# A change to a kernel

A Trainium2 kernel in raw Bass for eight cores. Each change is traced through the code before it is run; then its result is given, and at the end why.

## The inputs

From the reference program:

~~~python
D_MODEL = 1024
BATCH = 1
SEQ = 2048
DEPTH = 1
CHUNK = 64
Q_BLOCK = 128
EPS = 1e-6
FOX_HEADS = 8
FOX_HD = 64
FOX_W = FOX_HEADS * FOX_HD
MLA_HEADS = 8
MLA_NOPE = 64
MLA_ROPE = 32
MLA_V = 64
Q_LORA = 256
KV_LORA = 128
ROPE_THETA = 10000.0
MLA_W = MLA_HEADS * MLA_V
MIX_W = FOX_W + MLA_W
IN_SIZES = (FOX_W, FOX_W, FOX_W, FOX_HEADS, Q_LORA, KV_LORA, MLA_ROPE)
IN_COLS = int(sum(IN_SIZES))
IN_SPLITS = [int(s) for s in np.cumsum(IN_SIZES)[:-1]]
D_FF = 4 * D_MODEL
kernel_name = "hymba_fox_mla_sqrelu_block"
_drawn_inputs = setup_inputs
def setup_inputs(seed: int = 0) -> dict:
    key = jax.random.key(seed)
    ks = jax.random.split(key, 16)
    L = DEPTH
    def w(k, shape, fan_in):
        return jax.random.normal(k, shape, jnp.float32) * fan_in ** -0.5
    def gain(k, shape):
        return 1.0 + 0.05 * jax.random.normal(k, shape, jnp.float32)
    return {
        "x": jax.random.normal(ks[0], (BATCH, SEQ, D_MODEL), jnp.float32),
        "g_mix": gain(ks[1], (L, D_MODEL)),
        "w_in": w(ks[2], (L, D_MODEL, IN_COLS), D_MODEL),
        "b_f": 3.0 + 0.5 * jax.random.normal(ks[3], (L, FOX_HEADS), jnp.float32),
        "g_q": gain(ks[4], (L, Q_LORA)),
        "w_q_up": w(ks[5], (L, Q_LORA, MLA_HEADS * (MLA_NOPE + MLA_ROPE)), Q_LORA),
        "g_kv": gain(ks[6], (L, KV_LORA)),
        "w_kv_up": w(ks[7], (L, KV_LORA, MLA_HEADS * (MLA_NOPE + MLA_V)), KV_LORA),
        "w_o": w(ks[8], (L, MIX_W, D_MODEL), MIX_W),
        "g_mlp": gain(ks[9], (L, D_MODEL)),
        "w_ff1": w(ks[10], (L, D_MODEL, D_FF), D_MODEL),
        "w_ff2": w(ks[11], (L, D_FF, D_MODEL), D_FF),
        "g_final": gain(ks[12], (D_MODEL,)),
    }
def setup_inputs(seed=0):
    import zlib
    import numpy as np
    out = dict(_drawn_inputs(seed))
    spreads = {}
    factors = {'g_mix': 2.825, 'g_q': 8.0, 'g_kv': 8.0, 'g_mlp': 4.827}
    for name, (base, spread) in spreads.items():
        noise = np.random.default_rng([zlib.crc32(name.encode()), seed]).standard_normal(out[name].shape)
        drawn = base * np.exp(spread * noise) if base else spread * noise
        out[name] = __import__('jax').numpy.asarray(drawn.astype(out[name].dtype))
    for name, factor in factors.items():
        out[name] = (out[name] * factor).astype(out[name].dtype)
    return out
~~~

## The kernel

This version passes the check below. Parts that the changes do not touch are left out, as marked.

~~~python
from contextlib import ExitStack
from dataclasses import dataclass
from typing import Any
import numpy as np
import concourse.bass as bass
from concourse import mybir
F32 = mybir.dt.float32
F32R = mybir.dt.float32r
BF16 = mybir.dt.bfloat16
ALU = mybir.AluOpType
ACT = mybir.ActivationFunctionType
AX_X = mybir.AxisListType.X
CORES = 8
P = 128
SEQ, D_MODEL, D_FF = 2048, 1024, 4096
HEADS, HD = 8, 64
ROPE = 32
MLA_K = HD + ROPE
CHUNK = 64
# ... lines 20 to 22 left out
KC = D_MODEL // P
OWN = SEQ // CORES
BT = 256
BLOCKS = 1 + SEQ // BT
KT = SEQ // P
STEP = P // CORES
HALF = 512
# ... lines 30 to 57 left out
def cols(i, size):
    return slice(i * size, (i + 1) * size)
# ... lines 60 to 96 left out
def project(nc, ctx, block, io, keep, feat, v_dram, aug, fixed):
    sb, sem = makers(nc, ctx, "p")
    QTR = 4
# ... lines 100 to 136 left out
    gains, lat_gains = sb("gains", [P, KC]), sb("lat_gains", [P, 3])
    ones, junk = sb("ones", [P, P]), raw_rest[:, 2 * W_HEADS + 4 * BT:2 * W_HEADS + 4 * BT + P]
    ident, trig_q = keep["ident"], keep["trig_q"]
# ... lines 140 to 149 left out
    nq, ql_n = sums_home[:, 0:4, :], sb("ql_n", [P, 2, OWN])
# ... lines 151 to 172 left out
    def rope_raw(r):
        first = 4 * (r // 2) + r % 2
        return keep["q_raw"][2 * ROPE:3 * ROPE, first:first + 3:2, :]
# ... lines 176 to 182 left out
    def acts(n, c, tokens=slice(0, BT)):
        return act_hi[:, n % 2, c, tokens], act_lo[:, n % 2, c, tokens]
    def weights(c, first, width):
        return wk_hi[:, c, first:first + width], wk_lo[:, c, first:first + width]
    def v_part(n, t, c):
        return product(v_ps[t][:, :, :].rearrange("p a c -> p (a c)"), acts(n, c, cols(t, P)), wv[c], c == 0, c == KC - 1)
    def values(n, t):
        return nc.scalar.activation(v_stage[t], by_head(v_ps[t]), ACT.Identity, scale=rstd_t[:, n, t:t + 1]
# ... lines 191 to 195 left out
    def _(sp):
# ... lines 197 to 217 left out
        sp.dma_start(gains[:, :], io["gain_mix"]).then_inc(gains_landed, 16)
        consts = [(fixed, io["fixed_rows"]), (ident[:, :], io["ident"]), (trig_q[:, :], io["trig_q"]),
# ... lines 220 to 260 left out
    def _(pool):
        def add(out, a, b):
            return nc.gpsimd.tensor_tensor(out, a, b, ALU.add)
        def add_squares(n):
            first = QTR * n
            pool.wait_ge(squared, first + 2)
            if n > 0:
                pool.wait_ge(summed, first)
            add(lanes[:, :, :], square[:, 0], square[:, 1]).then_inc(summed, 1)
            for q in range(2, QTR):
                pool.wait_ge(squared, first + q + 1)
                pool.wait_ge(summed, first + q - 1)
                add(lanes[:, :, :], lanes[:, :, :], square[:, q % 2]).then_inc(summed, 1)
            pool.wait_ge(summed, first + QTR - 1)
# ... lines 275 to 289 left out
    def _(act):
# ... lines 291 to 300 left out
        def high_weight(i):
# ... lines 302 to 308 left out
            else:
                if i == 2 * KC - SHARED:
                    act.wait_ge(q_chunk_done, KC)
                nc.scalar.activation(wv[i - KC][0], w_raw[i % RAW][:, W_KEYS:W_KV], ACT.Identity,
                                     scale=gains[:, i - KC:i - KC + 1])
                dst, width = wk_hi[:, i - KC, :], W_KEYS
            c = i % KC
            nc.scalar.activation(dst, w_raw[i % RAW][:, 0:width], ACT.Identity, scale=gains[:, c:c + 1]
# ... lines 317 to 338 left out
        def gates(n):
# ... lines 340 to 344 left out
            steps = ((gate_z, gate[rows, n % 2, :], ACT.Identity, 1.0, bias[rows, :]),
# ... lines 346 to 348 left out
            for k, (dst, src, func, scale, add) in enumerate(steps):
                op = nc.scalar.activation(dst[rows, :], src, func, scale=scale, bias=add)
# ... lines 351 to 396 left out
    def _(dve):
# ... lines 398 to 406 left out
        def low_weight(i):
# ... lines 408 to 411 left out
            else:
                hi, lo, width = wk_hi[:, c, :], wk_lo[:, c, :], W_KEYS
                nc.vector.scalar_tensor_tensor(wv[c][1], w_raw[i % RAW][:, W_KEYS:W_KV], gains[:, c:c + 1],
                                               wv[c][0].bitcast(F32), ALU.mult, ALU.subtract)
            nc.vector.scalar_tensor_tensor(lo, w_raw[i % RAW][:, 0:width], gains[:, c:c + 1], hi.bitcast(F32),
# ... lines 417 to 442 left out
        def by_token(n):
            if n == 1:
                dve.wait_ge(const_landed, 16 * 7)
            for t in range(2):
                op = nc.vector.tensor_tensor_reduce(junk[:, :], rstd[:, n % 2, cols(t, P)], ident[:, :], 1.0, 0.0,
# ... lines 448 to 484 left out
        def rotate(r):
            b, odd = divmod(r, 2)
# ... lines 487 to 595 left out
    def _(pe):
        def k_part(n, m, c, shared=False):
            return product(k_ps[m // 2][:, m % 2, :], weights(c, COL_K + m * P, P), acts(n, c),
                           c == 0 and not (shared and m % 2), c == KC - 1, shared)
        def lm_part(n, i, c, shared=False):
            out = lm_ps[:, 0, :] if i == 0 else lm_ps[0:MISC, 1, :]
            w = weights(c, COL_LAT, KV_LORA) if i == 0 else weights(c, COL_MISC, MISC)
            return product(out, w, acts(n, c), c == 0 and not (shared and i), c == KC - 1, shared)
# ... lines 604 to 630 left out
        for c in range(KC):
            pe.wait_ge(w_ready, c + 1)
            pe.wait_ge(x_ready, c // XC + 1)
            for m in range(W_Q // P):
                last = product(q_ps[m // 2][:, m % 2, :], [w[c % Q_SLOTS][:, cols(m, P)] for w in wq], acts(0, c),
# ... lines 636 to 712 left out
UNIT = 4
UNITS = KT // UNIT
MAX_CHUNKS = [(1, 0, None), (1, 1, None), (1, 2, 0), (1, 3, HALF), (0, 0, 0), (0, 1, HALF)]
def fox(nc, ctx, block, io, keep, p, feat, v_dram, aug, fixed):
    sb, sem = makers(nc, ctx, "f")
    NU = HEADS * UNITS
# ... lines 719 to 737 left out
    PAIR = HALF // OWN
    def of_head(q, h):
        return q[:, h // PAIR, cols(h % PAIR, OWN)]
    def of_heads(q, first, count):
        return q[:, first // PAIR:(first + count) // PAIR, :]
# ... lines 743 to 754 left out
    mask, ident, ident_b = keep["fox_mask"], keep["ident"], keep["ident_b"]
# ... lines 756 to 773 left out
    before = [("max", 0, k) for k in range(6)] + [("row", 0, 0)]
    beside = {(h, u): [] for h in range(HEADS) for u in range(UNITS)}
    for h in range(HEADS):
        if 0 < h < HEADS - 1:
            beside[h, 0] += [("max", h + 1, k) for k in range(3, 6)]
            beside[h, 1] += [("row", h + 1, 0)]
        elif h == 0:
            beside[0, 0] += [("max", 1, k) for k in range(6)]
            beside[0, 1] += [("row", 1, 0)]
        lat_max = [("lat_max", h, k) for k in range(6)]
        if h + 1 < HEADS:
            beside[h, 1] += lat_max[:3]
            beside[h, 2] += lat_max[3:] + [("lat_turn", h, 0)]
        else:
            beside[h, 0] += lat_max[:3]
            beside[h, 1] += lat_max[3:]
            beside[h, 2] += [("lat_turn", h, 0)]
        if h + 2 < HEADS:
            beside[h, 3] += [("max", h + 2, k) for k in range(3)]
        if h == HEADS - 1:
            beside[h, 3] += [("lat_row", h // 2, 0)]
        elif h and h % 2 == 0:
            beside[h, 1] = [("lat_row", h // 2 - 1, 0)] + beside[h, 1]
    order = before + [x for part in beside.values() for x in part]
# ... lines 798 to 808 left out
    def first_col(u):
        return min(UNIT * STEP * u, OWN - NARROW)
    @block.sync
    def _(sp):
        def by_chunk(rows):
            return rows.rearrange("p (c n) -> p c n", c=CHUNKS)
        def load_keys(h):
            if h >= 2:
                sp.wait_ge(scored, UNITS * (h - 1))
# ... lines 818 to 820 left out
        def load_low_keys(h):
            if h >= 2:
                sp.wait_ge(scored, UNITS * (h - 1))
# ... lines 824 to 869 left out
        for h in range(2, HEADS):
            load_keys(h)
            load_low_keys(h)
            sp.wait_ge(weighed, UNITS * (h - 1))
# ... lines 874 to 914 left out
    def _(act):
# ... lines 916 to 919 left out
        def copy_output(h):
            act.wait_ge(weighed, UNITS * (h + 1))
# ... lines 922 to 924 left out
            nc.scalar.activation(o_raw[rows:rows + HD, h // 2, :], o_ps[0:HD, h % 2, 0:OWN], ACT.Copy)
            for k in range(HD // ONES):
                last = nc.scalar.activation(sums[rows + k * ONES:rows + (k + 1) * ONES, h // 2, :],
                                            o_ps[HD:HD + ONES, h % 2, 0:OWN], ACT.Copy)
            last.then_inc(o_read, 1)
        def exponentials(i):
            h, u = divmod(i, UNITS)
# ... lines 932 to 934 left out
            seen = slice(UNIT * STEP * u, OWN)
# ... lines 936 to 956 left out
        for b in range(2):
            act.wait_ge(p.plain_done, b + 1)
            nc.scalar.activation(p.nq[:, cols(b, 2), :], p.plain_ps[b][:, :, :], ACT.Copy, scale=MLA_K ** -0.5
                                 ).then_inc(p.plain_high, 1)
        repeat_keys(0)
        nc.scalar.activation(warm[:, :], ident[:, 0:1], ACT.Exp)
# ... lines 963 to 972 left out
        for i in range(NU):
            h, u = divmod(i, UNITS)
            if i + 2 < NU:
# ... lines 976 to 981 left out
            if u == UNITS - 1 and h + 2 < HEADS:
# ... lines 983 to 985 left out
    def _(dve):
# ... lines 987 to 991 left out
        def read(x):
# ... lines 993 to 1019 left out
            elif kind == "row":
                nc.vector.tensor_copy(of_head(qa_all, h)[ROW_M:ROW_M + 1], src[0:1, 0:OWN]).then_inc(x_read, 1)
# ... lines 1022 to 1024 left out
            else:
                part, low_half = divmod(h, 2)
# ... lines 1027 to 1042 left out
        for i in range(NU):
            for x in beside[divmod(i, UNITS)]:
                read(x)
    @block.tensor
    def _(pe):
        def score_chunk(x):
            kind, h, k = x
            i = INDEX[x]
            if i >= 2:
                pe.wait_ge(x_read, i - 1)
            if i == len(before):
                pe.wait_ge(abs_ready, 2)
            out = x_bank(i)
            if kind == "max":
                if k == 0:
                    pe.wait_ge(k_landed[h % 2], 32 * (h // 2 + 1))
                    if h < 2:
                        pe.wait_ge(one_landed[h], 16)
                    if h == 0:
                        pe.wait_ge(minus_landed, 16)
                    if h % GROUP == 0:
                        pe.wait_ge(q_high, h // GROUP + 1)
                t, c, _ = MAX_CHUNKS[k]
                last = nc.tensor.matmul(out, of_head(qa_all, h)[0:ROWS, cols(t, P)], keys_hi[h % 2][0:ROWS, c, :],
                                        start=True, stop=True)
            elif kind == "lat_max":
                t, c, _ = MAX_CHUNKS[k]
                if h % GROUP == 0 and k == 0:
                    pe.wait_ge(abs_high, h // GROUP + 1)
                    pe.wait_ge(qr_high, h // GROUP + 1)
                    pe.wait_ge(qr_ready, h // GROUP + 1)
                nc.tensor.matmul(out, qabs_hi[:, h, cols(t, P)], lat_hi[:, cols(c, HALF)], start=True, stop=False)
                last = nc.tensor.matmul(out, qr[0:3 * ROPE, h, cols(t, P)], krs[0:3 * ROPE, cols(c, HALF)],
                                        start=False, stop=True)
            elif kind == "row":
                pe.wait_ge(max_done, h + 1)
                for t in range(2):
                    last = nc.tensor.transpose(out[0:1, cols(t, P)], neg_max[:, h % 2, t:t + 1], ident[:, :])
            elif kind == "lat_row":
                pe.wait_ge(x_read, INDEX["lat_max", 2 * h + 1, 5] + 2)
                for k in range(4):
                    last = nc.tensor.transpose(out[0:1, cols(k, P)], neg_lat[:, 2 * h + k // 2, k % 2:k % 2 + 1], ident[:, :])
            else:
                part, low_half = divmod(h, 2)
                for t in range(4):
                    src = (lat_hi, lat_lo)[low_half][:, cols(4 * part + t, P)].bitcast(F32)
                    last = nc.tensor.transpose(out[:, cols(t, P)], src, ident[:, :])
            last.then_inc(x_scored, 1)
        def tile_of(i, b):
            return s_bank(i)[:, b // 2, cols(b % 2, OWN)]
        def scores(i):
            h, u = divmod(i, UNITS)
# ... lines 1095 to 1120 left out
            last.then_inc(scored, 1)
        def weigh(i, b):
            h, u = divmod(i, UNITS)
            s, j = h % 2, UNIT * u + b
            lo = min(STEP * j, OWN - FEWEST)
            if b == 0:
                if u == 0:
                    if h == 0:
                        pe.wait_ge(v_front_landed, 32)
                    elif h % 2:
                        pe.wait_ge(v_landed[1], 16 * (h // 2 + 1))
                    else:
                        pe.wait_ge(v_landed[0], 16 + 32 * (h // 2))
                    if h < 2:
                        pe.wait_ge(ones_set, h + 1)
                    if h == 1:
                        pe.wait_ge(p.rope_in, 4)
                    if h >= 2:
                        pe.wait_ge(o_read, h - 1)
                if i == UNITS - 1:
                    pe.wait_ge(v_landed[0], 16)
                pe.wait_ge(exped, i + 1)
            last = nc.tensor.matmul(o_ps[0:HD + ONES, s, lo:OWN], value_tile(s, j), e_full[i % E_SLOTS][:, b, lo:],
                                    start=j == 0, stop=j == KT - 1)
            if b == UNIT - 1:
                last.then_inc(weighed, 1)
        def absorb_heads(heads):
            for h in heads:
                g, k = divmod(h, GROUP)
                rows, out = cols(h % 2, HD), absorbed(g)[:, h % 2, k // 2, :]
                last = nc.tensor.matmul(out, keep["absorb_raw"][rows, h // 2, :], p.nq[rows, h // 2, :], start=True, stop=True)
                if k == GROUP - 1:
                    last.then_inc(abs_done, 1)
        maxima, row = before[:-1], before[-1]
        pe.wait_ge(p.v_read, 2 * (LAST - 1))
        for c in range(KC):
            last = p.value_part(LAST, 1, c)
            if c == KC - 1:
                last.then_inc(p.v_done, 1)
            k = c - (KC - len(maxima))
            if k == 0:
                pe.wait_ge(p.lm_read, LAST)
                pe.wait_ge(p.var_done, p.lat_summed)
            if k >= 0:
                score_chunk(maxima[k])
        pe.wait_ge(p.plain_high, 2)
        pe.wait_ge(p.absorb_landed, 16)
        absorb_heads(range(GROUP))
        score_chunk(row)
        pe.wait_ge(p.v_read, 2 * LAST)
        pe.wait_ge(p.rope_in, 2)
        absorb_heads(range(GROUP, HEADS))
# ... lines 1173 to 1181 stand in the diff
                weigh(i, b)
def latent(nc, io, keep, o_hi, o_lo):
    with ExitStack() as ctx:
        sb, sem = makers(nc, ctx, "m")
        GROUP = 4
        GROUPS = HEADS // GROUP
        NU = GROUPS * KT
        SLOTS = 4
        PER = KT // 2
        lats, turned = (keep["lat_hi"], keep["lat_lo"]), keep["latt"]
        krs, qabs, qr = keep["krs"], (keep["qabs_hi"], keep["qabs_lo"]), keep["qr"]
        MIN_COLS = NARROW // GROUP
        SUM_LAG = 1
        SPLIT_AT = range(KT - 2 * W_SPLIT, KT)
        w_hi, w_lo = keep["w_first_hi"], keep["w_first_lo"]
        FOX_AT = 8
        e_full = sb("e_full", [P, SLOTS, 2, HALF])
        o_sb, inv = sb("o", [P, 2, HALF]), sb("inv", [P, HALF])
        added_up = sb("added_up", [P, GROUPS, 2, HALF])
        ol = keep["ol"]
        wv_raw = sb("wv_raw", [P, HEADS, P])
        wv = [keep["wv_hi"], keep["wv_lo"]]
        mask, ident_b = keep["lat_mask"], keep["ident_b"]
        ones = keep["ones"]
        s_ps = keep["psum"][:, 0:4, :].rearrange("p (a b) c -> p a b c", a=2)
        o_ps, m_ps = keep["psum"][:, 4:6, :], keep["psum"][:, 6:8, :]
        wv_landed, ones_set = sem("wv_landed"), sem("ones_set")
        scored, exped, weighed = sem("scored"), sem("exped"), sem("weighed")
        cleared, added, summed = sem("cleared"), sem("added"), sem("summed")
        copied, normed, dve_step = sem("copied"), sem("normed"), sem("dve_step")
        weights_landed, w_high = sem("weights_landed"), sem("w_high")
        wv_high, wv_ready, fox_normed, fox_high, fox_ready = (sem("wv_high"), sem("wv_ready"), sem("fox_normed"),
                                                               sem("fox_high"), sem("fox_ready"))
        def pieces(j):
            own = j % PER * STEP
            lo = min(own, P - MIN_COLS)
            diagonal = (0, j // PER, lo, own + CHUNK // CORES - lo)
            return [diagonal, (1, 1, 0, 0)] if j < PER else [diagonal]
        with nc.Block() as block:
            @block.sync
            def _(sp):
                sp.dma_start(wv_raw[:, :, :], io["w_v_up"]).then_inc(wv_landed, 16)
                for t in range(W_RAW):
                    sp.dma_start(keep["w_raw"][:, t, :], io["w_o"][t]).then_inc(weights_landed, 16)
                sp.wait_ge(weights_landed, 16 * W_RAW)
            @block.gpsimd
            def _(pool):
                pool.wait_ge(wv_high, 1)
                nc.gpsimd.tensor_tensor(wv[1][:, :, :], wv_raw[:, :, :], wv[0][:, :, :].bitcast(F32), ALU.subtract
                                        ).then_inc(wv_ready, 1)
                pool.wait_ge(fox_high, 1)
                nc.gpsimd.tensor_tensor(o_lo[:, 0:4, :], keep["q_raw"][:, 0:4, :], o_hi[:, 0:4, :].bitcast(F32),
                                        ALU.subtract).then_inc(fox_ready, 1)
            @block.scalar
            def _(act):
# ... lines 1237 to 1254 left out
                for i in range(NU):
                    g, j = divmod(i, KT)
                    if i + 2 < NU:
# ... lines 1258 to 1266 left out
                    if j % PER == PER - 1 and i + 1 < NU:
                        copy_output(g, j // PER)
            @block.vector
            def _(dve):
# ... lines 1271 to 1274 left out
                def add_up(i):
                    g, j = divmod(i, KT)
# ... lines 1277 to 1303 left out
                beside = {1 + k: (norm_fox, (k,)) for k in range(5)}
                for n in range(2 * GROUPS - 1):
                    beside.update({(n + 1) * PER + SUM_LAG + 1 + k: (norm, (*divmod(n, 2), k)) for k in range(GROUP + 3)})
                add_up(0)
                for i in range(NU + SUM_LAG):
                    if i + 1 < NU:
                        add_up(i + 1)
                    if i in beside:
                        step, which = beside.pop(i)
# ... lines 1313 to 1319 left out
                assert not beside
            @block.tensor
            def _(pe):
                def heads(ap, lo=0):
                    return ap.rearrange("p (h c) -> p h c", h=GROUP)[:, :, lo:]
                def scores(i):
                    g, j = divmod(i, KT)
# ... lines 1327 to 1340 left out
                def weigh(i):
                    g, j = divmod(i, KT)
# ... lines 1343 to 1350 left out
                def sum_up(n):
                    g, t = divmod(n, 2)
                    pe.wait_ge(added, (n + 1) * PER)
                    if g > 0:
                        pe.wait_ge(normed, n - 1)
                    nc.tensor.matmul(m_ps[:, t, :], ones[:, :], added_up[:, g, t, :], start=True, stop=True).then_inc(summed, 1)
                for i in range(2):
                    scores(i)
                pe.wait_ge(ones_set, 1)
                for i in range(NU):
                    if i + 2 < NU:
                        scores(i + 2)
                    weigh(i)
                    if i % PER == SUM_LAG and i > PER:
                        sum_up(i // PER - 1)
                sum_up(2 * GROUPS - 1)
def finish(nc, io, keep, o_hi, o_lo, out):
    with ExitStack() as ctx:
        sb, sem = makers(nc, ctx, "c")
        RAW, RING = W_RAW, 6
        TT = OWN // P
        FT = D_FF // P
        LEAD = 2
        HIDDEN = 3
        FOX = KC // 2
        GROUP = 4
        stream = [("o", t) for t in range(KC)] + [("in", f) for f in range(LEAD)]
        for f in range(FT):
            stream += [("in", f + LEAD)] * (f + LEAD < FT) + [("out", f)]
        TILE = {x: i for i, x in enumerate(stream)}
        raw = keep["w_raw"]
        OWN_SLOTS = RING - W_SPLIT
        ring = []
        for part in ("hi", "lo"):
            first, own = keep[f"w_first_{part}"], sb(f"w_{part}", [P, OWN_SLOTS, D_MODEL], F32R)
            ring.append([first[:, i, :] for i in range(W_SPLIT)] + [own[:, i, :] for i in range(OWN_SLOTS)])
        w_hi, w_lo = ring
        wv, ol = [keep["wv_hi"], keep["wv_lo"]], keep["ol"]
        o_last, inv = sb("o_last", [P, HALF]), sb("inv", [P, HALF])
        x_own = keep["q_raw"][:, :, :].rearrange("p a b -> p (a b)").rearrange("p (t d) -> p t d", t=TT)
        x2 = keep["work_raw"][:, :].rearrange("p (t d) -> p t d", t=TT)
        works = [keep["work_hi"], keep["work_lo"]]
        acts = [t[:, 0:KC * OWN].rearrange("p (c n) -> p c n", c=KC) for t in works]
        h_hi, h_lo = (t[:, KC * OWN:(KC + HIDDEN) * OWN].rearrange("p (c n) -> p c n", c=HIDDEN) for t in works)
        relu = sb("relu", [P, 2, OWN])
        hidden = keep["absorb_raw"][:, :, :].rearrange("p a b -> p (a b)").rearrange("p (b n) -> p b n", b=2)
        junk = keep["lat_hi"][:, 0:D_MODEL]
        gains, last_gain = sb("gains", [P, KC]), keep["latt"][:, 0:KC, :].rearrange("p t c -> p (t c)")
        small = sb("small", [P, 8, TT])
        half_sums = sb("half_sums", [P, TT, 2])
        ident = keep["ident"]
        y_ps = keep["psum"][:, 0:4, :].rearrange("p (t b) c -> p t b c", t=TT)
        t_ps, u_ps = keep["psum"][:, 4:6, :], keep["psum"][:, 6:8, :]
        o_ps, m_ps = t_ps[:, 1, :], u_ps[:, 1, :]
# ... lines 1405 to 1410 stand in the diff
        half_done = sem("half_done")
        normed, up_done, up_high, up_ready = sem("normed"), sem("up_done"), sem("up_high"), sem("up_ready")
        x2_done, turned, act_high, act_ready = sem("x2_done"), sem("turned"), sem("act_high"), sem("act_ready")
        u_read, h_squared, h_high, h_ready = (sem("u_read"), sem("h_squared"), sem("h_high"),
                                                     sem("h_ready"))
        summed, factor_done, y_done, final_in, dev_in, dev_done = (
            sem("summed"), sem("factor_done"), sem("y_done"), sem("final_in"), sem("dev_in"), sem("dev_done"))
        scaled, dve_step, stored = sem("scaled"), sem("dve_step"), sem("stored")
        gained, root_done, act_scaled = sem("gained"), sem("root_done"), sem("act_scaled")
        SUM, MEAN, FACTOR, REST2, VAR2, DEV2, ROOT2, ROUGH2 = range(8)
        A, B, C = range(FT - 3, FT)
        LAST_PARTS = [(A, 0, 0), (A, 0, 1), (B, 0, 0), (B, 0, 1), (A, 1, 0), (B, 1, 0),
                      (C, 0, 0), (C, 0, 1), (C, 1, 0), (A, 1, 1), (B, 1, 1), (C, 1, 1)]
        with nc.Block() as block:
            @block.sync
            def _(sp):
                source = {"o": io["w_o"], "in": io["w_ff1"], "out": io["w_ff2"]}
                for i, (kind, t) in enumerate(stream):
                    if i < RAW:
                        continue
                    if i == RAW:
                        sp.dma_start(x_own[:, :, :], io["x_own"].rearrange("(t p) d -> p t d", p=P)).then_inc(x_landed, 16)
                        for dst, src in ((gains[:, :], io["gain_mlp"]),
                                         (last_gain[:, :], io["gain_final"].to_broadcast([P, D_MODEL]))):
                            sp.dma_start(dst, src).then_inc(const_landed, 16)
                    if i >= RAW + W_SPLIT:
                        sp.wait_ge(w_ready, i - RAW + 1 - W_SPLIT)
                    sp.dma_start(raw[:, i % RAW, :], source[kind][t]).then_inc(w_landed[i % RAW], 16)
                for t in range(TT):
                    for half, done in ((0, scaled), (1, act_scaled)):
                        sp.wait_ge(done, t + 1)
                        sp.dma_start(out[cols(t, P), cols(half, HALF)], x2[:, t, cols(half, HALF)]).then_inc(stored, 16)
                sp.wait_ge(stored, 16 * TT * 2)
            @block.scalar
            def _(act):
                def high_weight(i):
                    if i >= RAW:
                        act.wait_ge(w_landed[i % RAW], 16 * (i // RAW))
                    if i >= RING:
                        act.wait_ge(w_used, i - RING + 1)
# ... lines 1451 to 1457 stand in the diff
                    if f >= 2:
                        act.wait_ge(h_squared, f - 1)
                    nc.scalar.activation(relu[:, f % 2, :], h_ps[:, f % 2, 0:OWN], ACT.Relu).then_inc(u_read, 1)
                    act.wait_ge(h_squared, f + 1)
                    if f >= HIDDEN:
                        act.wait_ge(w_used, TILE["out", f - HIDDEN] + 1)
                    nc.scalar.activation(h_hi[:, f % HIDDEN, :], hidden[:, f % 2, :], ACT.Copy).then_inc(h_high, 1)
                def high_output(p):
                    act.wait_ge(up_done, p + 1)
                    nc.scalar.activation(o_hi[:, FOX + p, :], up_ps[p], ACT.Copy).then_inc(up_high, 1)
                for i in range(W_SPLIT, FOX):
                    high_weight(i)
                for p in range(2):
                    high_output(p)
                for i in range(FOX, RING):
                    high_weight(i)
                for p in range(2, HEADS // 2):
                    high_output(p)
                for i in range(RING, KC + LEAD):
                    high_weight(i)
                act.wait_ge(const_landed, 16 * 2)
                for c in range(KC):
                    high_act(c)
                high_weight(KC + LEAD)
                for t in range(TT):
                    act.wait_ge(x2_done, 2 * TT)
                    if t:
                        act.wait_ge(summed, t)
                    nc.scalar.activation(junk[:, :], x2[:, t, :], ACT.Square, accum_out=small[:, SUM, t:t + 1]
                                         ).then_inc(summed, 1)
                done = KC + LEAD + 1
                for f in range(FT):
                    relus(f)
                    for i in range(done, min(done + 2, len(stream))):
                        high_weight(i)
                    done = min(done + 2, len(stream))
                assert done == len(stream)
                for t in range(TT):
                    for half in range(2):
                        act.wait_ge(final_in, 2 * t + half + 1)
                        if t or half:
                            act.wait_ge(summed, TT + 2 * t + half)
                        nc.scalar.activation(junk[:, cols(half, HALF)], x2[:, t, cols(half, HALF)], ACT.Square,
                                             accum_out=half_sums[:, t, half:half + 1]).then_inc(summed, 1)
                    act.wait_ge(dev_in, t + 1)
                    nc.scalar.activation(small[:, DEV2, t:t + 1], small[:, VAR2, t:t + 1], ACT.Sqrt).then_inc(dev_done, 1)
                for t in range(TT):
                    act.wait_ge(gained, t + 1)
                    act.wait_ge(root_done, t + 1)
                    nc.scalar.activation(x2[:, t, cols(1, HALF)], x_own[:, t, cols(1, HALF)], ACT.Copy,
                                         scale=small[:, ROOT2, t:t + 1]).then_inc(act_scaled, 1)
            @block.gpsimd
            def _(pool):
                for t in range(TT):
                    pool.wait_ge(final_in, 2 * t + 2)
                    nc.gpsimd.tensor_tensor(x_own[:, t, cols(1, HALF)], x2[:, t, cols(1, HALF)], last_gain[:, cols(1, HALF)],
                                            ALU.mult).then_inc(gained, 1)
            @block.vector
            def _(dve):
                link = Chain(dve, dve_step)
                def low_weight(i):
                    dve.wait_ge(w_high, i + 1 - W_SPLIT)
                    nc.vector.tensor_tensor(w_lo[i % RING], raw[:, i % RAW, :], w_hi[i % RING].bitcast(F32),
# ... lines 1521 to 1527 stand in the diff
                    if f >= 2:
                        dve.wait_ge(h_ready, f - 1)
                    r = relu[:, f % 2, :]
                    nc.vector.tensor_tensor(hidden[:, f % 2, :], r, r, ALU.mult).then_inc(h_squared, 1)
                def low_hidden(f):
                    dve.wait_ge(h_high, f + 1)
                    nc.vector.tensor_tensor(h_lo[:, f % HIDDEN, :], hidden[:, f % 2, :], h_hi[:, f % HIDDEN, :].bitcast(F32),
                                            ALU.subtract).then_inc(h_ready, 1)
                def low_output(p):
                    dve.wait_ge(up_high, p + 1)
                    nc.vector.tensor_tensor(o_lo[:, FOX + p, :], up_ps[p], o_hi[:, FOX + p, :].bitcast(F32), ALU.subtract
                                            ).then_inc(up_ready, 1)
                for i in range(FOX):
                    if i >= W_SPLIT:
                        low_weight(i)
                    link(nc.vector.reciprocal(inv[:, cols(i, P)], m_ps[:, cols(i, P)]))
                hi, lo = (w[:, 1].rearrange("p h c -> p (h c)") for w in ol[1])
                link(nc.vector.tensor_tensor(o_last[:, :], o_ps, inv[:, :], ALU.mult))
                link(nc.vector.tensor_copy(hi, o_last[:, :]))
                nc.vector.tensor_tensor(lo, o_last[:, :], hi.bitcast(F32), ALU.subtract).then_inc(normed, 1)
                for p in range(2):
                    low_output(p)
                for i in range(FOX, RING):
                    low_weight(i)
                for p in range(2, HEADS // 2):
                    low_output(p)
                for i in range(RING, KC + LEAD):
                    low_weight(i)
                dve.wait_ge(x_landed, 16)
                for half in range(2):
                    if half == 0:
                        dve.wait_ge(half_done, 1)
                    else:
                        dve.wait_ge(const_landed, 16 * 2)
                        for c in range(4):
                            low_act(c)
                        dve.wait_ge(w_used, KC)
                    for t in range(TT):
                        nc.vector.tensor_tensor(x2[:, t, cols(half, HALF)], y_ps[:, t, half, :], x_own[:, t, cols(half, HALF)],
                                                ALU.add).then_inc(x2_done, 1)
                for c in range(4, KC):
                    low_act(c)
                low_weight(KC + LEAD)
                dve.wait_ge(summed, TT)
                link(nc.vector.tensor_scalar(small[:, MEAN, :], small[:, SUM, :], 1.0 / D_MODEL, EPS, ALU.mult, ALU.add))
                nc.vector.reciprocal(small[:, FACTOR, :], small[:, MEAN, :]).then_inc(factor_done, 1)
                done = KC + LEAD + 1
                for f in range(FT):
                    squares(f)
                    for i in range(done, min(done + 1, len(stream))):
                        low_weight(i)
# ... lines 1579 to 1582 left out
                def add_last(t):
                    for half in range(2):
                        dve.wait_ge(y_done, 2 * t + half + 1)
                        part = x2[:, t, cols(half, HALF)]
                        nc.vector.scalar_tensor_tensor(part, y_ps[:, t, half, :], small[:, FACTOR, t:t + 1], part, ALU.mult,
                                                       ALU.add).then_inc(final_in, 1)
                def last_variance(t):
                    dve.wait_ge(summed, TT + 2 * t + 1)
                    link(nc.vector.tensor_scalar(small[:, REST2, t:t + 1], half_sums[:, t, 0:1], 1.0 / D_MODEL, EPS,
                                                 ALU.mult, ALU.add))
                    dve.wait_ge(summed, TT + 2 * t + 2)
                    nc.vector.scalar_tensor_tensor(small[:, VAR2, t:t + 1], half_sums[:, t, 1:2], 1.0 / D_MODEL,
                                                   small[:, REST2, t:t + 1], ALU.mult, ALU.add).then_inc(dev_in, 1)
                def last_inverse(t):
                    var, dev, r, a = (small[:, k, t:t + 1] for k in (VAR2, DEV2, ROOT2, ROUGH2))
                    dve.wait_ge(dev_done, t + 1)
                    link(nc.vector.reciprocal(r, dev))
                    link(nc.vector.tensor_tensor(a, r, r, ALU.mult))
                    link(nc.vector.tensor_tensor(a, a, var, ALU.mult))
                    link(nc.vector.tensor_scalar(a, a, -0.5, 1.5, ALU.mult, ALU.add))
                    nc.vector.tensor_tensor(r, r, a, ALU.mult).then_inc(root_done, 1)
                def scale_last(t):
                    dve.wait_ge(root_done, t + 1)
                    first = x2[:, t, cols(0, HALF)]
                    nc.vector.scalar_tensor_tensor(first, first, small[:, ROOT2, t:t + 1], last_gain[:, cols(0, HALF)],
                                                   ALU.mult, ALU.mult).then_inc(scaled, 1)
                dve.wait_ge(factor_done, 1)
                add_last(0)
                last_variance(0)
                add_last(1)
                last_inverse(0)
                last_variance(1)
                scale_last(0)
                last_inverse(1)
                scale_last(1)
            @block.tensor
            def _(pe):
                def product(out, w, a, start, stop):
                    for k, (i, j) in enumerate(((0, 0), (0, 1), (1, 0))):
                        op = nc.tensor.matmul(out, w[i], a[j], start=start and k == 0, stop=stop and k == 2)
                    return op
                def split(i):
                    if i >= W_SPLIT:
                        pe.wait_ge(w_ready, i + 1 - W_SPLIT)
                def part_out(x, left, t, half, first, final):
                    i = TILE[x]
                    return product(y_ps[:, t, half, :], [a[:, cols(t, P)] for a in left],
                                   [w[i % RING][:, cols(half, HALF)] for w in ring], first, final)
                def rows_out(x, left, first, final):
                    split(TILE[x])
                    for t in range(TT):
                        for half in range(2):
                            last = part_out(x, left, t, half, first, final)
                    last.then_inc(w_used, 1)
                def heads_out(t):
                    return ("o", t), (o_hi[:, t, :], o_lo[:, t, :])
# ... lines 1639 to 1657 stand in the diff
                        for n, (a, b) in enumerate(((0, 0), (0, 1), (1, 0))):
                            last = nc.tensor.matmul(up_ps[p], wv[a][:, h, :], ol[g][b][:, :, k, :],
                                                    start=h % 2 == 0 and n == 0, stop=h % 2 == 1 and n == 2)
                    last.then_inc(up_done, 1)
                for t in range(FOX - 1):
                    rows_out(*heads_out(t), t == 0, False)
                for p in range(2):
                    values_up(p)
                rows_out(*heads_out(FOX - 1), False, False)
                pe.wait_ge(normed, 1)
                for p in range(2, HEADS // 2):
                    values_up(p)
                for half in range(2):
                    for k in range(FOX, KC):
                        if half == 0:
                            pe.wait_ge(up_ready, k - FOX + 1)
                            split(TILE["o", k])
                        for t in range(TT):
                            last = part_out(*heads_out(k), t, half, False, k == KC - 1)
                        if half == 1:
                            last.then_inc(w_used, 1)
                            if k == KC - 3:
                                for c in range(4):
# ... lines 1681 to 1691 stand in the diff
                    rows_out(("out", f), (h_hi[:, f % HIDDEN, :], h_lo[:, f % HIDDEN, :]), f == 0, False)
                hidden_in(FT - 1)
                for f, t, half in LAST_PARTS:
                    pe.wait_ge(h_ready, f + 1)
                    split(TILE["out", f])
                    last = part_out(("out", f), (h_hi[:, f % HIDDEN, :], h_lo[:, f % HIDDEN, :]), t, half, False, f == C)
                    if f == C:
                        last.then_inc(y_done, 1)
def program(nc, io, out):
    feat = nc.dram_tensor("feat", [2, W_HEADS, SEQ], F32).ap()
    v_dram = nc.dram_tensor("v_dram", [HEADS, P, KT, HD], F32).ap()
    fixed = nc.dram_tensor("fixed", [4, SEQ], F32).ap()
    aug = nc.dram_tensor("aug", [HEADS, 2, SEQ], F32).ap()
    with ExitStack() as kept:
        keep = {"psum": kept.enter_context(nc.psum_tensor("psum", [P, 8, HALF], F32))}
        def hold(name, shape, dt):
            keep[name] = kept.enter_context(nc.sbuf_tensor(f"k_{name}", shape, dt))
        hold("lat_hi", [P, SEQ], F32R)
        hold("lat_lo", [P, SEQ], F32R)
        hold("krs", [P, SEQ], F32R)
        hold("q_raw", [P, HEADS, OWN], F32)
        hold("work_hi", [P, 2 * KC * BT], F32R)
        hold("work_lo", [P, 2 * KC * BT], F32R)
        hold("work_raw", [P, KC * BT], F32)
        hold("absorb_raw", [P, HEADS // 2, P], F32)
        hold("ident", [P, P], F32)
        hold("ident_b", [P, P], BF16)
        hold("fox_mask", [P, 4 * STEP], BF16)
        hold("lat_mask", [P, 5 * (CHUNK // CORES)], BF16)
        hold("trig_q", [2 * ROPE, OWN], F32)
        hold("value_hi", [P, KC * W_HEADS], F32R)
        hold("qr", [P, HEADS, OWN], F32R)
        hold("latt", [P, KT, P], F32)
        for i, name in enumerate(("qabs_hi", "qabs_lo")):
            keep[name] = keep["value_hi"][:, cols(i, HEADS * OWN)].rearrange("p (h n) -> p h n", h=HEADS)
        with ExitStack() as ctx, nc.Block() as block:
            projected = project(nc, ctx, block, io, keep, feat, v_dram, aug, fixed)
            fox(nc, ctx, block, io, keep, projected, feat, v_dram, aug, fixed)
        hold("o_hi", [P, KC, OWN], F32R)
        hold("o_lo", [P, KC, OWN], F32R)
        hold("w_raw", [P, W_RAW, D_MODEL], F32)
        hold("w_first_hi", [P, W_SPLIT, D_MODEL], F32R)
        hold("w_first_lo", [P, W_SPLIT, D_MODEL], F32R)
        hold("wv_hi", [P, HEADS, P], F32R)
        hold("wv_lo", [P, HEADS, P], F32R)
        hold("ones", [P, P], F32)
        places = [[keep[k][:, KC // 2:, :] for k in ("o_hi", "o_lo")], [keep[k][:, 0:4, :] for k in ("qabs_hi", "qabs_lo")]]
        keep["ol"] = [[ap.rearrange("p a b -> p (a b)").rearrange("p (t h c) -> p t h c", t=2, h=4) for ap in pair]
                      for pair in places]
        latent(nc, io, keep, keep["o_hi"], keep["o_lo"])
        finish(nc, io, keep, keep["o_hi"], keep["o_lo"], out)
def swapped(first):
    part = first + np.arange(ROPE)
    return np.concatenate([part, np.roll(part, ROPE // 2)])
def angles():
    half = ROPE // 2
# ... lines 1748 to 1751 left out
def shape_constants(core):
# ... lines 1753 to 1759 left out
    first = CHUNK // CORES
    lat_mask = np.concatenate([np.full((P, 4 * first), MASKED), np.tile(np.where(p < CHUNK, 0.0, MASKED), (1, first))], axis=1)
    return {
        "trig_k": trig,
        "trig_q": trig[:, core::CORES],
        "ident": np.eye(P, dtype=np.float32),
# ... lines 1766 to 1771 left out
def kernel(**inputs):
# ... lines 1773 to 1809 left out
    for core in range(CORES):
# ... lines 1811 to 1814 left out
    out_own = nc.dram_tensor("out", [OWN, D_MODEL], F32, kind="ExternalOutput").ap()
# ... lines 1816 to 1818 left out
    for core in range(CORES):
        out[core::CORES] = results[core]["out"]
    return out[None]
~~~

## The check

Each version is built for the chip and then run in the instruction-level simulator with its race detector on. The run must end, and the outputs must be finite and agree with the reference within bounds. A version can fail by a data race, a semaphore race, a deadlock, NaN or inf, wrong values, a read of memory that it has not written, or a refusal by the build. The simulator fills memory that was never written with NaN and refuses most reads of bytes that still belong to an earlier tile.

## Change 1, to the kernel above

~~~diff
--- before.py
+++ after.py
@@ -1173,9 +1173,13 @@
         for i in range(2):
             scores(i)
         for i in range(NU):
+            extra = beside[divmod(i, UNITS)]
+            if i % UNITS == UNITS - 1 and i + 2 < NU:
+                for x in extra[:1]:
+                    score_chunk(x)
+                extra = extra[1:]
             if i + 2 < NU:
                 scores(i + 2)
-            extra = beside[divmod(i, UNITS)]
             for b in range(UNIT):
                 for x in extra[len(extra) * b // UNIT:len(extra) * (b + 1) // UNIT]:
                     score_chunk(x)
@@ -1405,6 +1409,7 @@
         up_ps = [bank[:, i, 0:OWN] for i in range(2) for bank in (t_ps, u_ps)]
         h_ps = t_ps
         turn_ps = [bank[:, i, 0:OWN] for bank in (t_ps, u_ps) for i in range(2)]
+        turn_ps += [u_ps[:, i, cols(half, OWN)] for i in range(2) for half in range(2)]
         const_landed, x_landed = sem("const_landed"), sem("x_landed")
         w_landed = [sem(f"w_landed{i}") for i in range(RAW)]
         w_high, w_ready, w_used = sem("w_high"), sem("w_ready"), sem("w_used")
@@ -1451,7 +1456,7 @@
                     nc.scalar.activation(w_hi[i % RING], raw[:, i % RAW, :], ACT.Copy).then_inc(w_high, 1)
                 def high_act(c):
                     act.wait_ge(turned, c + 1)
-                    nc.scalar.activation(acts[0][:, c, :], turn_ps[c % 4], ACT.Identity, scale=gains[:, c:c + 1]
+                    nc.scalar.activation(acts[0][:, c, :], turn_ps[c], ACT.Identity, scale=gains[:, c:c + 1]
                                          ).then_inc(act_high, 1)
                 def relus(f):
                     act.wait_ge(w_used, TILE["in", f] + 1)
@@ -1521,7 +1526,7 @@
                                             ALU.subtract).then_inc(w_ready, 1)
                 def low_act(c):
                     dve.wait_ge(act_high, c + 1)
-                    nc.vector.scalar_tensor_tensor(acts[1][:, c, :], turn_ps[c % 4], gains[:, c:c + 1],
+                    nc.vector.scalar_tensor_tensor(acts[1][:, c, :], turn_ps[c], gains[:, c:c + 1],
                                                    acts[0][:, c, :].bitcast(F32), ALU.mult, ALU.subtract).then_inc(act_ready, 1)
                 def squares(f):
                     dve.wait_ge(u_read, f + 1)
@@ -1639,19 +1644,20 @@
                 def turn(c):
                     for t in range(TT):
                         pe.wait_ge(x2_done, TT * (c // 4) + t + 1)
-                        last = nc.tensor.transpose(turn_ps[c % 4][:, cols(t, P)], x2[:, t, cols(c, P)], ident[:, :])
+                        last = nc.tensor.transpose(turn_ps[c][:, cols(t, P)], x2[:, t, cols(c, P)], ident[:, :])
                     last.then_inc(turned, 1)
-                def hidden_in(f):
+                def hidden_in(f, first=0, count=KC):
                     i = TILE["in", f]
                     split(i)
                     if f >= 2:
                         pe.wait_ge(u_read, f - 1)
-                    for c in range(KC):
-                        if f == 0:
-                            pe.wait_ge(act_ready, max(c + 1, 5))
+                    for c in range(first, first + count):
+                        if f < LEAD:
+                            pe.wait_ge(act_ready, c + 1)
                         last = product(h_ps[:, f % 2, 0:OWN], [w[i % RING][:, cols(c, P)] for w in ring],
                                        [a[:, c, :] for a in acts], c == 0, c == KC - 1)
-                    last.then_inc(w_used, 1)
+                    if c == KC - 1:
+                        last.then_inc(w_used, 1)
                 def values_up(p):
                     for h in (2 * p, 2 * p + 1):
                         g, k = divmod(h, GROUP)
@@ -1681,11 +1687,14 @@
                                     turn(c)
                     if half == 0:
                         last.then_inc(half_done, 1)
+                pe.wait_ge(act_ready, 2)
+                for f in range(LEAD):
+                    hidden_in(f, 0, KC // 2)
+                pe.wait_ge(act_ready, 4)
                 for c in range(4, KC):
-                    pe.wait_ge(act_ready, c - 3)
                     turn(c)
                 for f in range(LEAD):
-                    hidden_in(f)
+                    hidden_in(f, KC // 2, KC // 2)
                 for f in range(A):
                     hidden_in(f + LEAD)
                     pe.wait_ge(h_ready, f + 1)
~~~

### Trace

1. The hunks in order.
 - Fox, PE loop: `extra` is taken earlier. At `i % UNITS == UNITS - 1 and i + 2 < NU` its first chunk is scored before `scores(i + 2)`. Touches `x_bank`, `x_read`, `x_scored`, `k_landed`, `q_high`.
 - Finish, `turn_ps`: four entries are appended, all in `u_ps` (banks 6 and 7).
 - `high_act` and `low_act`: index `turn_ps[c]` instead of `turn_ps[c % 4]`.
 - `turn`: same index change. `hidden_in`: takes `first` and `count`, waits `act_ready` for `f < LEAD`, increments `w_used` only at `c == KC - 1`.
 - PE main line: the first half of both hidden tiles moves before turns 4 to 7. The per-turn wait `act_ready, c - 3` becomes one wait for 4.

2. Fox: which chunk moves? `beside[h, 3]` holds `("max", h + 2, k)` for k = 0..2 when h is 0 to 5. For h = 6 it is empty, so `extra[:1]` and `extra[1:]` are empty lists. For h = 7, i = 31 and `i + 2 < NU` is false. At i = 3 the chunk is ("max", 2, 0); at i = 15 it is ("max", 5, 0); the last is i = 23, ("max", 7, 0). The order of chunks is unchanged, so `INDEX` still agrees with the DVE's `read` order.

3. Can the earlier chunk deadlock? It waits `k_landed[h % 2]` for head h+2. `load_keys(h + 2)` waits `scored >= UNITS * (h + 1)`, which is 4 for i = 3. PE has then issued scores 0..4, so `scored` reaches 5 without `scores(5)`. SP also passes the earlier head's `weighed` wait. For head 3 at i = 7 that is `weighed >= 4`, and weighs 0..6 are already issued. At i = 23 the load of head 7 waits `scored >= 24`, and scores 0..24 are issued. The printed waits are met. The remaining two chunks are spread over b = 0..3 by the slices, and together they cover the list once. The bodies of `read` and the low-key work are left out. No printed line makes an earlier chunk's read need `scores(i + 2)`.

4. The places in `turn_ps`. `t_ps` is banks 4 and 5, `u_ps` banks 6 and 7. Entries 0..3 are the lower halves of banks 4, 5, 6, 7. The appended comprehension gives entry 4 = bank 6 cols 0..255, 5 = bank 6 cols 256..511, 6 = bank 7 cols 0..255, 7 = bank 7 cols 256..511. All eight indices exist and each stays within 512 columns.

5. Do the early hidden products overwrite turned data? `hidden_in(0, 0, 4)` writes bank 4, `hidden_in(1, 0, 4)` bank 5. They hold turns 0 and 1, read by `high_act` and then `low_act`. `pe.wait_ge(act_ready, 2)` comes after both readers of both banks. Closed. Turns 4 and 6 reuse the bytes of turns 2 and 3, and `pe.wait_ge(act_ready, 4)` covers those.

6. Are the open groups in banks 4 and 5 disturbed? The group starts at `c == 0` and stops at `c == KC - 1`, with turns 4..7 in between. The Trainium skill's page on PSUM says that a `first_mm` clears bits of its own bank only. Turns 4..7 write banks 6 and 7, so both partial sums survive. Turn 5 may clear the bits of turn 4 in bank 6, but not its data, and nothing accumulates there.

7. Counts. The first half increments nothing in `w_used`; the second increments at c = 7, so `w_used` goes 8, 9, 10. `relus(0)` waits `TILE["in", 0] + 1` = 9 and `relus(1)` waits `TILE["in", 1] + 1`, both correct. For later f the defaults give the full range and one increment.

8. Deadlock in finish? PE's wait for `act_ready >= 4` needs `low_act(0..3)`, issued by DVE before its `w_used, KC` wait and fed by turns 0..3 at k = 5. Turns 4..7 need `x2_done` 3 and 4, which DVE gives after `w_used` 8, already incremented. `split` of tiles 8 and 9 needs `low_weight(8)` and `low_weight(9)`, earlier on DVE. `high_weight(9)` needs `w_used >= 4`. No cycle.

9. What orders turn 5 against the readers of turn 4? `turn(4)` ends with `last.then_inc(turned, 1)`, making `turned` 5. ACT then passes `act.wait_ge(turned, c + 1)` for c = 4 and reads `turn_ps[4]`, bank 6 lower, all 128 partitions. PE meanwhile enters `turn(5)`. Its only wait is `x2_done, TT * (c // 4) + t + 1`, that is 3 and 4, already met by turn 4. It writes bank 6 upper on the same partitions. Nothing between these two lines orders them. Bytes are disjoint, but the bank and quadrants are the same.

10. Does disjointness save it? The Trainium skill's PSUM page says that two engines on one bank and quadrant at once collide even at disjoint columns, with wrong read data, and that guards must be by bank. The same holds for `turn(7)` against `high_act(6)` in bank 7.

11. A second pair: after `act_high` reaches 5, DVE runs `low_act(4)` on bank 6 lower. ACT goes on to `high_act(5)`, which waits only `turned >= 6` and reads bank 6 upper. Two readers from different engines are also in that page's collision list. Before the change, turns 4 and 5 lay in banks 4 and 5, so neither pair shared a bank; the old `c % 4` rotation gave each neighbouring turn its own bank.

12. Weighing. The fox reorder, the counts, the open accumulation groups and the reuse of banks 4 and 5 all close. The fault met first is the unordered PE write of `turn(5)` in bank 6 beside ACT's read for `high_act(4)`, followed by the ACT and DVE reads of that bank. The missing order is certain. That the accesses overlap in time is likely, as both are released by the end of turn 4. If only overlapping bytes were compared, the values would come out right. The forecast is a PSUM bank conflict, reported as a data race.

Verdict before the run: it fails with a data race (chance of passing: 36 in 100).

### Result

The version failed with a data race.

~~~text
PsumBankConflict: PSUM bank conflict (core 0): Activation READ(psum) and the earlier PE WRITE(psum) both use PSUM bank 6, partitions 0-31, and nothing orders them: the earlier instruction is PE instruction #2875 and engine Activation is only synchronized with PE instructions through #2873.
Prior Instruction I-7053 :  PE Matmult wait:S[c_x2_done]>=4 out=[dt.float32@psum_set+3456:[[4096, 128], [1, 128]]] in=[dt.float32@k_ident_set:[[128, 128], [1, 128]], dt.float32@k_work_raw_set+1664:[[2048, 128], [1, 128]]] start_tensor_calc=True stop_tensor_calc=True is_transpose=True tile_size=(128, 128) tile_position=(0, 0)  update:S[c_turned]++1
Current Instruction I-6057 : ACT Activation wait:S[c_turned]>=5 out=[dt.float32r@k_work_hi_set+1024:[[4096, 128], [1, 256]]] in=[dt.float32@psum_set+3072:[[4096, 128], [1, 256]], 0, dt.float32@c_gains_set+4:[[8, 128], [1, 1]], 0] func=ActivationFunctionType.Identity  update:S[c_act_high]++1
~~~

## Trying a fix

Steps 9 and 10 found this fault. Offset 3072 is `turn_ps[4]`, read by `high_act(4)` at `turned >= 5`; 3456 is the second half of `turn(5)`, PE #2875. Both lie in bank 6, while #2873 ends `turn(4)`. Each late turn needs its own bank; banks 0 to 3 are free then.

~~~diff
--- before.py
+++ after.py
@@ -1410,5 +1410,5 @@
         h_ps = t_ps
         turn_ps = [bank[:, i, 0:OWN] for bank in (t_ps, u_ps) for i in range(2)]
-        turn_ps += [u_ps[:, i, cols(half, OWN)] for i in range(2) for half in range(2)]
+        turn_ps += [y_ps[:, t, half, 0:OWN] for t in range(TT) for half in range(2)]
         const_landed, x_landed = sem("const_landed"), sem("x_landed")
         w_landed = [sem(f"w_landed{i}") for i in range(RAW)]
~~~

Turns 4 to 7 get banks 0 to 3, so the pairs of steps 9 to 11 share none. `turn(4)` writes bank 0 after `x2_done >= 3`, and the other banks are written after 4, when DVE has read them all. The output products restart these banks only after `act_ready` 8. The open groups in banks 4 and 5 stay untouched and no count changes. The remaining risk is a fault in left-out lines. Chance of passing: 90 in 100.

The patched version passed the check.

The run confirms that the fault is gone; the patched version was not run on a chip. The patch cures it without added waits and gives up only the late places in `u_ps`. "Each late turn needs its own bank" is too strong: a wait for the earlier turn's readers would also order a shared bank. "banks 0 to 3 are free then" is false for bank 3 at `x2_done` 3; DVE may read it until 4.

## Why change 1 failed

The deciding rule is in the message and in the Trainium skill's PSUM page: ordering is owed per bank and 32-partition quadrant, not per address. In the kernel before the change, `turn_ps[c % 4]` put neighbouring turns in different banks, and the per-turn wait `act_ready, c - 3` covered the readers of the turn four places earlier.

On a chip, accesses that overlap in time collide: PSUM_COLLISION and mostly wrong read data by that page (not run).

The trace in hindsight. The forecast was right, by the true cause. Step 9 decided it, and step 10 supplied the rule that disjoint columns do not help. Step 3 rested partly on left-out bodies of `read` and the key loads; the patched version keeps that fox reorder, so its pass settles the doubt for the simulator. The second pair of step 11, `low_act(4)` beside `high_act(5)`, is not named by the message; the patched version does not have it, since those turns lie in banks 0 and 1. The bank 7 pair of step 10 is gone too, with turns 6 and 7 in banks 2 and 3.

To carry over. When a change gives PSUM tiles new places, list the bank and the 32-partition quadrants of each tile that is in flight. Then check that any two accesses by different engines to one bank and quadrant are ordered, two reads included, even where the columns are disjoint.
